# A change to a kernel

A Trainium2 kernel in raw Bass. Each change is traced through the code before it is run; then its result is given, and at the end why.

## The inputs

From the reference program:

~~~python
D_MODEL = 1024
BATCH = 1
SEQ = 1024
DEPTH = 1
CTX_LEN = 256
GRID_W = 64
ROPE_BASE = 10000.0
NORM_EPS = 1e-6
DA_HEADS = 4
DA_QK_DIM = 64
DA_V_DIM = 2 * DA_QK_DIM
DA_WIDTH = DA_HEADS * DA_V_DIM
Q_BLOCK = 128
GLA_HEADS = 4
GLA_K_DIM = 64
GLA_V_DIM = 128
GLA_WIDTH = GLA_HEADS * GLA_V_DIM
GLA_GATE_RANK = 16
GLA_GATE_TAU = 16.0
GLA_CHUNK = 64
MIX_WIDTH = DA_WIDTH + GLA_WIDTH
IN_PROJ_SIZES = (DA_HEADS * 2 * DA_QK_DIM, DA_HEADS * 2 * DA_QK_DIM, DA_WIDTH,
                 GLA_HEADS * GLA_K_DIM, GLA_HEADS * GLA_K_DIM, GLA_WIDTH, GLA_WIDTH,
                 GLA_GATE_RANK, GLA_GATE_RANK)
IN_PROJ_DIM = sum(IN_PROJ_SIZES)
N_GROUPS = 4
EXPERTS_PER_GROUP = 8
N_EXPERTS = N_GROUPS * EXPERTS_PER_GROUP
TOP_K = 2
EXPERT_HIDDEN = 512
DISPATCH_BLOCK = 128
D_RNN = 1024
RNN_BLOCKS = 8
RNN_BLOCK_W = D_RNN // RNN_BLOCKS
CONV_W = 4
LRU_C = 8.0
N_HEADS = 8
QK_NOPE = 128
QK_ROPE = 64
QK_DIM = QK_NOPE + QK_ROPE
V_DIM = 128
Q_LORA = 256
KV_LORA = 256
def setup_inputs(seed=0):
    out = dict(first_inputs(seed))
    for name, value in second_inputs(seed + 1).items():
        if name != "x":
            out[name + "_2"] = value
    return out
def setup_inputs(seed=0):
    import zlib
    import numpy as np
    out = dict(_drawn_inputs(seed))
    spreads = {}
    factors = {'norm_mix_g': 3.309,
     'norm_ffn_g': 3.288,
     'da_lambda': 6.051,
     'da_subln_g': 3.209,
     'gla_gate_b': 2.945,
     'gla_norm_g': 5.729,
     'router_group_b': 8.0,
     'router_expert_b': 4.739,
     'lru_ba_2': 46.541,
     'lru_bx_2': 33.235,
     'q_norm_g_2': 4.217,
     'qk_norm_q_g_2': 3.609,
     'qk_norm_k_g_2': 4.458,
     'router_bg_2': 13.088,
     'router_be_2': 4.722}
    for name, (base, spread) in spreads.items():
        noise = np.random.default_rng([zlib.crc32(name.encode()), seed]).standard_normal(out[name].shape)
        drawn = base * np.exp(spread * noise) if base else spread * noise
        out[name] = jnp.asarray(drawn.astype(out[name].dtype))
    for name, factor in factors.items():
        out[name] = (out[name] * factor).astype(out[name].dtype)
    return out
~~~

## The kernel

This version passes the check below. Parts that the changes do not touch are left out, as marked.

~~~python
from contextlib import ExitStack
import numpy as np
import concourse.bass as bass
from concourse import mybir
P = 128
F32 = mybir.dt.float32
F32R = mybir.dt.float32r
I32 = mybir.dt.int32
U32 = mybir.dt.uint32
ALU = mybir.AluOpType
ACT = mybir.ActivationFunctionType
AX_X = mybir.AxisListType.X
BANK = 512
D = 1024
KD = D // P
T = 1024
TT = T // P
# ... lines 18 to 20 left out
        self.eng, self.sem, self.n, self.base = eng, sem, 0, 0
# ... lines 22 to 33 left out
        self.nc, self.ctx, self.stage_sems = nc, ctx, []
        self.first, self.early = ExitStack(), ExitStack()
    def sem(self, name):
        s = self.nc.alloc_semaphore(name)
        self.stage_sems.append(s)
        return s
# ... lines 40 to 43 left out
    def keep(self, name, shape, dt=F32):
        return self.ctx.enter_context(self.nc.sbuf_tensor(name, shape, dt))
    def keep_early(self, name, shape, dt=F32):
        return self.early.enter_context(self.nc.sbuf_tensor(name, shape, dt))
    def keep_first(self, name, shape, dt=F32):
# ... lines 49 to 51 left out
    core.ident = core.keep("ident", [P, P])
    core.eps = core.keep("eps", [P, 1])
    core.ones = core.keep("ones", [P, P])
    core.chunk_incl = core.keep("chunk_incl", [P, P])
    core.chunk_suffix = core.keep("chunk_suffix", [P, P])
    core.before = core.keep("before", [P, P])
    core.causal = core.keep("causal", [P, P])
def column_rows(inp):
    rows = lambda a: a.rearrange("(n p) -> n p", p=P)
# ... lines 61 to 89 left out
    w_loaded = [core.sem(f"open_w_loaded{k}") for k in range(KD)]
# ... lines 91 to 107 left out
        sb = lambda name, shape: ctx.enter_context(nc.sbuf_tensor("open_" + name, shape, F32, side="right"))
        slab = sb("slab", [P, KD, RUN])
# ... lines 110 to 115 left out
        ps = ctx.enter_context(nc.psum_tensor("open_ps", [P, BANKS, BANK], F32))
# ... lines 117 to 121 left out
            def _(sp):
                def load_rows(j):
                    for label, r in rows_at[j][0]:
                        at = (at1, at2)[j][label]
                        sp.dma_start(flat[j][at, :], r).then_inc(v_loaded[j], 16)
                load_rows(0)
                for k in range(KD):
                    sp.dma_start(slab[:, k], w[:, k, 0:RUN]).then_inc(w_loaded[k], 16)
                for i, (rows, _, _) in enumerate(tiles):
                    sp.dma_start(xt[:, i], rows).then_inc(x_loaded[i], 16)
                load_rows(1)
# ... lines 133 to 286 left out
def pair(core, ctx, name, shape, side="left"):
    return [ctx.enter_context(core.nc.sbuf_tensor(f"{name}_{part}", shape, F32R, side=side)) for part in ("high", "low")]
# ... lines 289 to 292 left out
        p, k, toks = at
        return self.parts[k // self.each][p, k % self.each, toks]
def low_part(nc, low, x, high):
    return nc.vector.tensor_tensor(low, x, high.bitcast(F32), ALU.subtract)
def split_matmuls(nc, dst, terms):
    for k, (a_high, a_low, b_high, b_low) in enumerate(terms):
        nc.tensor.matmul(dst, a_high, b_low, start=(k == 0), stop=False)
        nc.tensor.matmul(dst, a_low, b_high, start=False, stop=False)
        last = nc.tensor.matmul(dst, a_high, b_high, start=False, stop=(k == len(terms) - 1))
    return last
def feature_major(rows, kd=KD):
    return rows.rearrange("p (k q) -> p q k", k=kd)
def linear(core, name, h, kc, tokens, w, out, features_first, n_slabs, tail=0, S=512):
# ... lines 306 to 308 left out
    BUF = 4
    assert per % 2 == 0 and (2 * per) % BUF == 0
    wv = w.rearrange("(k p) n -> p k n", p=P)
    split_h = not isinstance(h, list)
    chunk = max(1, kc // 4)
    PARTS = kc // chunk
# ... lines 315 to 317 left out
    w_loaded = [core.sem(f"{name}_w_loaded{b}") for b in range(2)]
    w_high = core.sem(f"{name}_w_high")
    w_split = core.sem(f"{name}_w_split")
    summed = core.sem(f"{name}_summed")
    copied = [core.sem(f"{name}_copied_act"), core.sem(f"{name}_copied_dve")]
    stored = [core.sem(f"{name}_stored{b}") for b in range(BUF)]
    turns = n_slabs // 2
    total = n_slabs * per + (per if tail else 0)
    with ExitStack() as ctx:
        raw = ctx.enter_context(nc.sbuf_tensor(f"{name}_slab", [P, 2, chunk, S], F32))
        high, low = pair(core, ctx, f"{name}_w", [P, 2, kc, S])
        hh, hl = pair(core, ctx, f"{name}_h", [P, kc, tokens]) if split_h else h
        stage = ctx.enter_context(nc.sbuf_tensor(f"{name}_stage", [P, BUF, BANK], F32))
        ps = ctx.enter_context(nc.psum_tensor(f"{name}_ps", [P, BUF, BANK], F32))
        with nc.Block() as block:
# ... lines 333 to 386 left out
            def copy_item(eng, copy, turn, n, width):
                eng.wait_ge(summed, turn * (2 * per) + (2 * per + n + 1))
                eng.wait_ge(stored[n % BUF], (turn * (2 * per // BUF) + (n // BUF + 1)) * 16)
                width = BANK if features_first else width
                copy(stage[:, n % BUF, 0:width], ps[:, n % BUF, 0:width]).then_inc(copied[n % 2], 1)
            @block.scalar
            def _(act):
# ... lines 394 to 396 left out
                def high_slab(turn, b, width):
                    act.wait_ge(summed, turn * (2 * per) + (b + 1) * per)
                    for i in range(PARTS):
                        act.wait_ge(w_loaded[i % 2], (turn * PARTS + (b * (PARTS // 2) + i // 2 + 1)) * 16)
                        nc.scalar.copy(high[:, b, i * chunk:(i + 1) * chunk, 0:width], raw[:, i % 2, :, 0:width]) \
                            .then_inc(w_high, 1)
                def items(turn, b, s, width, then=None):
                    for j in range(per):
# ... lines 405 to 410 left out
                        if features_first:
                            f, th = j // (tokens // BANK), j % (tokens // BANK)
                            dst = out[bass.ds(s * S + f * P, P), th * BANK:(th + 1) * BANK]
                        else:
                            dst = out[j * P:(j + 1) * P, bass.ds(s * S, width)]
                        act.dma_start(dst, stage[:, n % BUF, 0:BANK if features_first else width]) \
                            .then_inc(stored[n % BUF], 16)
                for i in range(PARTS):
                    act.wait_ge(w_loaded[i % 2], 16 * (i // 2 + 1))
                    nc.scalar.copy(high[:, 0, i * chunk:(i + 1) * chunk, 0:S], raw[:, i % 2, :, 0:S]).then_inc(w_high, 1)
                    if split_h:
                        for k in range(i * chunk, (i + 1) * chunk):
                            nc.scalar.copy(hh[:, k], h[:, k]).then_inc(h_high, 1)
# ... lines 424 to 435 left out
                for b in range(BUF):
                    act.wait_ge(stored[b], 16 * (len(range(b, total, BUF)) + 1))
            @block.vector
            def _(dve):
                dve.sem_inc(copied[1], 2)
                dve.sem_inc(w_split, 2)
                def low_slab(turn, b, width):
                    for i in range(PARTS):
                        part = slice(i * chunk, (i + 1) * chunk)
                        dve.wait_ge(w_high, turn * (2 * PARTS) + (b * PARTS + i + 1))
                        low_part(nc, low[:, b, part, 0:width], raw[:, i % 2, :, 0:width],
                                 high[:, b, part, 0:width]).then_inc(w_split, 1)
                def items(turn, b, width, then=None):
# ... lines 449 to 454 left out
                for i in range(PARTS):
                    part = slice(i * chunk, (i + 1) * chunk)
                    dve.wait_ge(w_high, i + 1)
                    low_part(nc, low[:, 0, part, 0:S], raw[:, i % 2, :, 0:S], high[:, 0, part, 0:S]).then_inc(w_split, 1)
                    if split_h:
                        for k in range(i * chunk, (i + 1) * chunk):
                            dve.wait_ge(h_high, k + 1)
                            low_part(nc, hl[:, k], h[:, k], hh[:, k]).then_inc(h_split, 1)
                low_slab(0, 1, S)
                items(0, 0, S)
                if turns > 1:
                    items(0, 1, S, (1, 0, S))
                    if turns > 2:
                        with dve.Fori(0, turns - 2) as it:
                            items(it + 1, 0, S, (it + 1, 1, S))
                            items(it + 1, 1, S, (it + 2, 0, S))
                    items(turns - 1, 0, S, (turns - 1, 1, S))
# ... lines 472 to 478 stand in the diff
    core.v1, core.at1 = place_columns(core, "v1", tables[0])
    core.v2, core.at2 = place_columns(core, "v2", tables[1])
    core.mods = core.keep_early("mods", [P, 2, 2 * KD])
    core.mix_scale = core.keep_early("mix_scale", [P, 2, KD])
    core.cond = core.keep_early("cond", [P, KD, LANE])
    core.pick_wide = core.keep_early("pick_wide", [P, P])
    with ExitStack() as ctx:
        n_ctx = inp["ctx"].shape[1] // P
        hT = pair(core, ctx, "h1T", [P, KD, (n_ctx + TT) * P])
        shift = [core.mods[:, j, 0:KD] for j in range(2)]
        tiles = [(inp["ctx"][0, i * P:(i + 1) * P, :], core.mix_scale[:, 1], shift[1]) for i in range(n_ctx)]
# ... lines 490 to 496 stand in the diff
    nc = core.nc
    NK = proj.shape[0]
    KT = NK // P
    CT = KT - TT
    SCALE = DA_DIM ** -0.5
    with ExitStack() as ctx:
        sb = lambda n, s, d=F32: ctx.enter_context(nc.sbuf_tensor("da_" + n, s, d))
# ... lines 504 to 529 left out
        with ExitStack() as c2:
            s2 = lambda n, s, d=F32: c2.enter_context(nc.sbuf_tensor("da_" + n, s, d))
# ... lines 532 to 537 left out
            ps = [c2.enter_context(nc.psum_tensor(f"da_s{m}", [P, 3 * BANK], F32)) for m in range(2)]
            ps_t = c2.enter_context(nc.psum_tensor("da_t", [P, BANK], F32))
            ps_o = c2.enter_context(nc.psum_tensor("da_ops", [P, DA_H, DA_V], F32))
            with nc.Block() as block:
                @block.sync
                def _(sp):
                    sp.wait_ge(zero_ready, 1)
                    for rows in beyond_rows:
                        n = rows.shape[0] // P
                        sp.dma_start(rows.rearrange("(j p) n -> p j n", p=P),
                                     zero[:].unsqueeze(1).broadcast_to([P, n, D])).then_inc(zeros_stored, 16)
                    sp.wait_ge(zeros_stored, 16 * len(beyond_rows))
                @block.gpsimd
                def _(pool):
                    nc.gpsimd.memset(zero[:], 0.0).then_inc(zero_ready, 1)
                @block.tensor
                def _(pe):
# ... lines 555 to 570 left out
                    def copied(u, gi):
# ... lines 572 to 684 left out
def turn_normed(core, name, o, sums, g, mix):
    nc = core.nc
    H = o.shape[2]
    high, low = mix
# ... lines 689 to 691 left out
    with ExitStack() as ctx:
        ps = ctx.enter_context(nc.psum_tensor(f"{name}_ps", [P, 3, BANK], F32))
        src = lambda i: ps[:, i % 3].rearrange("p (h t) -> p h t", h=H)
        toks = lambda i: slice(i * P, (i + 1) * P)
        with nc.Block() as block:
            @block.scalar
            def _(act):
                nc.scalar.activation(sums[:, 1], sums[:, 0], ACT.Sqrt, scale=1.0 / P, bias=core.eps[:]).then_inc(rooted, 1)
                for i in range(TT):
                    act.wait_ge(turned, i + 1)
                    nc.scalar.activation(high[:, :, toks(i)], src(i), ACT.Identity, scale=g[:, 0:1]).then_inc(high_done, 1)
                act.wait_ge(high_done, TT)
            @block.tensor
            def _(pe):
                for i in range(TT):
                    pe.wait_ge(scaled, i + 1)
                    if i >= 3:
                        pe.wait_ge(low_done, i - 2)
                    for h in range(H):
                        last = nc.tensor.transpose(ps[:, i % 3, h * P:(h + 1) * P], o[:, i, h], core.ident[:])
                    last.then_inc(turned, 1)
# ... lines 713 to 730 left out
def diff_prepare(core, inp, proj, qT, kT, v, lam4, lam, neglam, g, CT, KT, mod_rows):
# ... lines 732 to 734 left out
    x_in = [core.sem(f"dap_x_in{b}") for b in range(XB)]
    v_in = core.sem("dap_v_in")
    small_in = core.sem("dap_small_in")
# ... lines 738 to 750 left out
    STEPS = CHUNKS * PAIRS
    WB = 4
# ... lines 753 to 762 left out
    with ExitStack() as ctx:
        sb = lambda n, s, d=F32: ctx.enter_context(nc.sbuf_tensor("dap_" + n, s, d))
        x = sb("x", [P, XB, 2 * W])
        slab = sb("ada_slab", [P, WB, 2, D])
# ... lines 767 to 774 left out
        ps = ctx.enter_context(nc.psum_tensor("dap_ps", [P, 2, 2 * BANK], F32))
        ps_a = ctx.enter_context(nc.psum_tensor("dap_ada", [P, 2, BANK], F32))
        ps_r = ctx.enter_context(nc.psum_tensor("dap_ada_row", [P, BANK], F32))
        psl = ctx.enter_context(nc.psum_tensor("dap_psl", [P, BANK], F32))
        with nc.Block() as block:
# ... lines 780 to 875 left out
            def _(act):
                act.wait_ge(lam_sum, 1)
                nc.scalar.activation(lam[:, 2:4], lam[:, 0:2], ACT.Exp).then_inc(lam_exp, 1)
                for i in range(STEPS):
# ... lines 880 to 890 left out
                    if j >= 1 and i % PAIRS < 2:
                        h = i % PAIRS
                        act.wait_ge(row_done, 2 * (j - 1) + h + 1)
                        nc.scalar.copy(made[:, j - 1, h * BANK:(h + 1) * BANK], ps_r[0:1, :]).then_inc(row_taken, 1)
                act.wait_ge(q_copied, TT)
            @block.tensor
            def _(pe):
                pe.wait_ge(lam_ready, 1)
                nc.tensor.matmul(psl[:, 0:1], core.ones[0:1, :], lam[:, 5:6], start=True, stop=True).then_inc(lam_wide, 1)
                def turn(i):
                    if i >= 2:
                        pe.wait_ge(k_copied, i - 1)
                    if i >= CT + 2:
                        pe.wait_ge(q_copied, i - CT - 1)
                    if i < CT:
                        pe.wait_ge(x_in[i % XB], 16 * (i // XB + 1))
                        src = x
                    else:
                        pe.wait_ge(rot, i - CT + 1)
# ... lines 910 to 914 left out
                def conditions(i):
# ... lines 916 to 919 left out
                    for h in range(2):
                        for k in range(k0, k0 + 2):
                            lane = slice(k % LANES * LANE, (k % LANES + 1) * LANE)
# ... lines 923 to 925 left out
                def wide_row(j, h):
                    part = slice(h * BANK, (h + 1) * BANK)
# ... lines 928 to 931 left out
                    nc.tensor.matmul(ps_r[:], core.ones[0:1, :], bias[:, j, part], start=False, stop=True).then_inc(row_done, 1)
# ... lines 933 to 942 left out
def rope_tables():
    n_freq, grid = 16, 64
    inv = np.power(np.float32(10000.0), -np.arange(n_freq, dtype=np.float32) / n_freq).astype(np.float32)
    tok = np.arange(T)
    pos = np.stack([tok // grid, tok % grid], -1).astype(np.float32)
    ang = (pos[:, :, None] * inv).astype(np.float32).reshape(T, 2 * n_freq)
# ... lines 949 to 955 stand in the diff
    C0 = 3 * 512
    HK = GLA_H * GLA_K
    HV = GLA_H * GLA_V
    with ExitStack() as ctx:
        sb = lambda n, s, d=F32: ctx.enter_context(nc.sbuf_tensor("gla_" + n, s, d))
        qd = sb("q_dec", [P, TT, 2, 2, P])
        ki = sb("k_inv", [P, TT, 2, 2, P])
        state = sb("state", [P, KT, 2, 2, 2, GLA_V])
        decay = sb("decay", [P, KT, 2, 2, 2])
# ... lines 965 to 979 stand in the diff
        b_done = core.sem("gla_b_done")
        exp_done = core.sem("gla_exp_done")
# ... lines 982 to 986 left out
        with ExitStack() as c2:
            s2 = lambda n, s, d=F32: c2.enter_context(nc.sbuf_tensor("gla_" + n, s, d))
# ... lines 989 to 996 stand in the diff
            gates = s2("gates", [P, 2, 2 * HK])
            eb = s2("eb", [P, 2, 2, 2, P])
# ... lines 999 to 1012 stand in the diff
                    for i in range(KT):
                        if i >= RING:
# ... lines 1015 to 1029 stand in the diff
                    nc.gpsimd.memset(lrT[:], 1.0)
                    nc.gpsimd.memset(w2[:], 0.0)
                    nc.gpsimd.tensor_tensor(after[:, 0], core.chunk_suffix[:], core.ident[:], ALU.subtract)
                    nc.gpsimd.tensor_tensor(after[:, 1], core.chunk_incl[:], core.ident[:], ALU.subtract) \
# ... lines 1034 to 1053 stand in the diff
                        pe.wait_ge(g_ready, i + 1)
                        if i >= 1:
                            pe.wait_ge(exp_done, i)
                        x = gates[:, i % 2]
                        for d, incl in enumerate((core.chunk_incl, core.chunk_suffix)):
                            for c in range(2):
                                nc.tensor.matmul(ps_b[:, (2 * d + c) * P:(2 * d + c + 1) * P],
                                                 x[:, d * HK + c * P:d * HK + (c + 1) * P], incl[:], start=True, stop=True)
                            last = nc.tensor.matmul(ps_k[:, d * HK:(d + 1) * HK], after[:, d], x[:, d * HK:(d + 1) * HK],
# ... lines 1063 to 1071 stand in the diff
                    def chunk_states(i):
                        pe.wait_ge(ke_ready, i + 1)
                        if i >= 1:
                            pe.wait_ge(ds_copied, i)
                        for d in range(2):
                            for c in range(2):
                                for odd in range(2):
                                    for s in range(2):
                                        rows, r, h = slice(64 * s, 64 * s + 64), 64 * odd, 2 * c + odd
                                        last = nc.tensor.matmul(ps_s[r:r + 64, s, d, c, :],
# ... lines 1082 to 1100 stand in the diff
                    def log_gate(i):
                        act.wait_ge(z_done, i + 1)
                        if i >= 1:
                            act.wait_ge(g_ready, i)
                        ch.link(nc.scalar.activation(az[:], ps_z[:], ACT.Abs))
                        ch.link(nc.scalar.activation(az[:], az[:], ACT.Exp, scale=-1.0))
                        nc.scalar.activation(az[:], az[:], ACT.Ln, bias=1.0).then_inc(ln_done, 1)
                    def exponentials(i):
                        b = i % 2
                        act.wait_ge(b_done, i + 1)
                        if i >= 2:
                            act.wait_ge(qk_used, i - 1)
                        flat = lambda x: x.rearrange("p d c t -> p (d c t)")
                        nc.scalar.activation(flat(eb[:, b]), ps_b[:], ACT.Exp, scale=1.0 / GLA_TAU)
                        nc.scalar.activation(flat(enb[:, b]), ps_b[:], ACT.Exp, scale=-1.0 / GLA_TAU)
# ... lines 1116 to 1135 stand in the diff
                            dve.wait_ge(b_done, i - 1)
                        V.scalar_tensor_tensor(gates[:, i % 2], ps_z[:], 0.0, az[:], ALU.min, ALU.subtract).then_inc(g_ready, 1)
# ... lines 1138 to 1143 stand in the diff
                        V.tensor_tensor(ke[:, b], k_rows, ek[:, b], ALU.mult).then_inc(ke_ready, 1)
                        dve.wait_ge(qk_turned, i + 1)
                        if i >= CT:
# ... lines 1147 to 1158 left out
                    def advance(before, after):
                        (t0, s0), (t1, s1) = before, after
                        for c in range(2):
                            ch.mark(V.scalar_tensor_tensor(state[:, t1, s1, 0, c], state[:, t0, s0, 0, c],
                                                           decay[:, t1, s1, 0, c:c + 1], state[:, t1, s1, 0, c],
# ... lines 1164 to 1176 stand in the diff
                            for s in range(2):
                                m = 2 * i + s
# ... lines 1179 to 1194 left out
        high, low = pair(core, right, "mixT_gla", [P, GLA_H, T], side="right")
# ... lines 1196 to 1198 left out
        with ExitStack() as c2:
            s2 = lambda n, s, d=F32: c2.enter_context(nc.sbuf_tensor("gla_" + n, s, d))
# ... lines 1201 to 1208 left out
            toks = lambda n: slice(tile_of(n) * P, (tile_of(n) + 1) * P)
# ... lines 1210 to 1327 left out
                def _(pool):
                    pool.wait_ge(silu_done, 1)
                    for n in range(TT):
                        pool.wait_ge(scaled, n + 1)
                        rows = o[:, n % OB].rearrange("p h d -> p (h d)")
                        nc.gpsimd.tensor_tensor(rows, rows, gr[:, tile_of(n)], ALU.mult).then_inc(gated, 1)
                    pool.wait_ge(gated, TT)
# ... lines 1335 to 1337 left out
    def __init__(self, core, ctx, name, G, rt, side="left"):
        sb = lambda n, s, d=F32: ctx.enter_context(core.nc.sbuf_tensor(f"{name}_{n}", s, d, side=side))
# ... lines 1340 to 1367 left out
def residual_norm(core, name, hT, w, x, gate, out, gain, shift, rows_out, router, choice, rt, w_pair=None, late=()):
# ... lines 1369 to 1371 left out
    wv = w.rearrange("(k p) n -> p k n", p=P)
    RB, XB, HB = 3, 3, 2
    w_in = [core.sem(f"{name}_w_in{b}") for b in range(RB)]
    x_in = [core.sem(f"{name}_x_in{b}") for b in range(XB)]
    small_in = core.sem(f"{name}_small_in")
    gain_in = core.sem(f"{name}_gain_in")
    late_in = core.sem(f"{name}_late_in")
    w_high, w_split = core.sem(f"{name}_w_high"), core.sem(f"{name}_w_split")
# ... lines 1380 to 1382 left out
    summed, rooted = core.sem(f"{name}_summed"), core.sem(f"{name}_rooted")
# ... lines 1384 to 1388 left out
    stored = [core.sem(f"{name}_stored{b}") for b in range(XB)]
    h_stored = [core.sem(f"{name}_h_stored{b}") for b in range(HB)]
    high, low = hT
    with ExitStack() as ctx:
        sb = lambda n, s, d=F32: ctx.enter_context(nc.sbuf_tensor(f"{name}_{n}", s, d))
        raw = sb("raw", [P, RB, D])
# ... lines 1395 to 1403 left out
        ps = ctx.enter_context(nc.psum_tensor(f"{name}_ps", [P, 2, 2 * BANK], F32))
        ps_t = ctx.enter_context(nc.psum_tensor(f"{name}_ps_t", [P, 2 * BANK], F32))
        ps_l = ctx.enter_context(nc.psum_tensor(f"{name}_ps_l", [P, 2, BANK], F32))
# ... lines 1407 to 1636 left out
    SLOTS, OVER, STEPS = rt.slots, rt.over, rt.steps
# ... lines 1638 to 1645 left out
        sb = lambda n, s, d=F32: ctx.enter_context(nc.sbuf_tensor(f"{name}_{n}", s, d))
# ... lines 1647 to 1668 left out
        ps_r = ctx.enter_context(nc.psum_tensor(f"{name}_ps_r", [P, TT, E], F32))
# ... lines 1670 to 1673 left out
            def _(sp):
                weights.load_first(sp)
            @block.gpsimd
            def _(pool):
                weights.clear_tokens(nc)
# ... lines 1679 to 1692 left out
            def _(act):
                act.wait_ge(shifted, 1)
                nc.scalar.activation(gx[:], gx[:], ACT.Exp).then_inc(exp_done, 1)
                act.wait_ge(shifted, 2)
                nc.scalar.activation(dd[:, :, 1], dd[:, :, 0], ACT.Exp).then_inc(exp_done, 1)
# ... lines 1698 to 1759 left out
    RAW, PARTS = 6, 6
# ... lines 1761 to 1764 left out
        self.raw = ctx.enter_context(core.nc.sbuf_tensor(f"{name}_raw", [P, self.RAW, self.chunk], F32))
# ... lines 1766 to 1803 left out
    HK = KD // 2
    PARTS, RAW, CHUNK = weights.PARTS, weights.RAW, weights.chunk
    assert rt.slots == P and F == BANK and E % 2 == 0
    x_loaded = [core.sem(f"{name}_x_loaded{b}") for b in range(2)]
    w_loaded, raw = weights.loaded, weights.raw
    w_high = core.sem(f"{name}_w_high")
    w_split = core.sem(f"{name}_w_split")
# ... lines 1811 to 1822 left out
    stored = [core.sem(f"{name}_stored{b}") for b in range(2)]
    with ExitStack() as ctx:
        sb = lambda n, s, d=F32: ctx.enter_context(nc.sbuf_tensor(f"{name}_{n}", s, d))
        w_h, w_l = pair(core, ctx, f"{name}_w", [P, PARTS, CHUNK])
        rows = [sb(f"rows{b}", [P, 1], I32) for b in range(2)]
# ... lines 1828 to 2069 left out
    stored = [core.sem(f"{name}_stored{b}") for b in range(2)]
    with ExitStack() as ctx:
        sb = lambda n, s, d=F32: ctx.enter_context(nc.sbuf_tensor(f"{name}_{n}", s, d))
        rows = [sb(f"rows{b}", [P, 1], I32) for b in range(2)]
# ... lines 2074 to 2078 left out
        hT = sb("hT", [P, KF, P])
# ... lines 2080 to 2292 left out
    w_loaded = core.sem(f"{name}_w_loaded")
# ... lines 2294 to 2304 left out
    stored = core.sem(f"{name}_stored")
    store_seen = core.sem(f"{name}_store_seen")
    with ExitStack() as ctx:
        sb = lambda n, s, d=F32: ctx.enter_context(nc.sbuf_tensor(f"{name}_{n}", s, d))
        gu, dn = sb("gu", [P, KD, 2, F]), sb("dn", [P, KF, D])
        rows, x, xT = sb("rows", [P, 1], I32), sb("x", [P, D]), sb("xT", [P, KD, P])
# ... lines 2311 to 2322 left out
            def _(sp):
                def load(j):
                    sp.wait_ge(stored, j * 16 + 16)
                    e = sp.value_load(rt.block_e[0:1, bass.ds(j, 1)], min_val=0, max_val=E - 1)
                    for dst, src in ((gu[:, :, 0, :], gate_v), (gu[:, :, 1, :], up_v), (dn[:], down_v)):
                        sp.dma_start(dst, src[bass.ds(e, 1)].rearrange("e p k n -> p (e k) n")).then_inc(w_loaded, 16)
                ahead.load(sp)
                each_in_use(sp, load)
            @block.gpsimd
            def _(pool):
                def gather(j):
                    pool.wait_ge(stored, j * 16 + 16)
                    nc.gpsimd.tensor_copy(rows[:], rt.row_tok[:, bass.ds(j + E0, 1)]).then_inc(rows_named, 1)
                    pool.wait_ge(rows_named, j + 1)
                    pool.sem_inc(rows_seen, 1)
                    pool.indirect_dma_start(out=x[:], out_offset=None, in_=xn_rows,
                                            in_offset=bass.IndirectOffsetOnAxis(ap=rows[:, 0:1], axis=0)) \
                        .then_inc(x_loaded, 16)
                each_in_use(pool, gather)
# ... lines 2342 to 2422 left out
            def _(pool):
                for i in range(TT):
                    if i >= YB:
                        pool.wait_ge(y_used, i - YB + 1)
                    for z in range(2):
                        pool.indirect_dma_start(out=y[i % YB][z][:], out_offset=None, in_=y_rows,
                                                in_offset=bass.IndirectOffsetOnAxis(ap=rt.dest[:, i, z:z + 1], axis=0)) \
                            .then_inc(y_in[i % YB], 16)
# ... lines 2431 to 2447 left out
            def _(dve):
                for i in range(TT):
                    dve.wait_ge(weighted, i + 1)
                    rr = r[:, i % XB]
                    nc.vector.scalar_tensor_tensor(rr, y[i % YB][1][:], rt.weight[:, i, 1:2], rr, ALU.mult, ALU.add) \
                        .then_inc(y_used, 1)
                    dve.wait_ge(y_used, i + 1)
                    dve.wait_ge(ahead.loaded[i // (TT // 2)], 16)
                    nc.vector.tensor_tensor(rr, rr, xt[:, i], ALU.add).then_inc(added, 1)
# ... lines 2457 to 2794 left out
            def _(pool):
                for b in range(2):
                    last = nc.gpsimd.memset(xp[b][:, 0:CONV - 1], 0.0)
                last.then_inc(padded, 1)
# ... lines 2799 to 3417 left out
def merged_product(core, name, o, oT, w, aT, gT, mT):
# ... lines 3419 to 3433 left out
    with ExitStack() as ctx:
# ... lines 3435 to 3438 left out
        ps = ctx.enter_context(nc.psum_tensor(f"{name}_ps", [P, 2, 2 * BANK], F32))
        halves = [slice(h * BANK, (h + 1) * BANK) for h in range(2)]
        with nc.Block() as block:
# ... lines 3442 to 3458 left out
                def part(c, h, k):
                    dst, b, toks = ps[:, c % 2, halves[h]], c % BUF, halves[h]
                    nc.tensor.matmul(dst, w_h[:, b, k], o_l[:, k, toks], start=(k == 0), stop=False)
                    nc.tensor.matmul(dst, w_l[:, b, k], o_h[:, k, toks], start=False, stop=False)
                    return nc.tensor.matmul(dst, w_h[:, b, k], o_h[:, k, toks], start=False, stop=(k == KD - 1))
# ... lines 3464 to 3504 left out
            def _(pool):
                for c in range(KD):
                    pool.wait_ge(a_in[c % BUF], 16 * (c // BUF + 1))
                    pool.wait_ge(ga_done, c + 1)
                    nc.gpsimd.tensor_tensor(a[:, c % BUF], a[:, c % BUF], ga[:], ALU.mult).then_inc(a_gated, 1)
            @block.vector
            def _(dve):
# ... lines 3512 to 3521 left out
                for c in range(KD):
# ... lines 3523 to 3530 left out
                    low_part(nc, mT[1][:, c], a[:, b], mT[0][:, c]).then_inc(merged, 1)
# ... lines 3532 to 3537 left out
def mixer2(core, inp, x3, s, x4, xn, router, new_choice, rt):
    nc = core.nc
    with ExitStack() as ctx:
        raw = ExitStack()
        qnT = raw.enter_context(nc.sbuf_tensor("qnT", [P, MLA_H, T], F32, side="right"))
# ... lines 3543 to 3560 left out
def second_block(core, inp, x3, s, x4, xn, y, out):
    nc = core.nc
    with ExitStack() as ctx:
# ... lines 3564 to 3567 left out
        F = inp["exp_w1_2"].shape[3]
# ... lines 3569 to 3587 left out
def program(nc, inp, out):
    n_ctx = inp["ctx"].shape[1]
    def scratch(name, shape):
# ... lines 3591 to 3599 stand in the diff
        mix_da = pair(core, right, "mixT_da", [P, DA_H, T], side="right")
# ... lines 3601 to 3607 stand in the diff
        x1, x3, x4 = (scratch(f"x{i}", (T, D)) for i in (1, 3, 4))
        xn1, xn2 = scratch("xn1", (T, D)), scratch("xn2", (T, D))
        s = {name: scratch(name, shape) for name, shape in (
# ... lines 3611 to 3631 left out
~~~

## The check

Each version is built for the chip and then run in the instruction-level simulator with its race detector on. The run must end, and the outputs must be finite and agree with the reference within bounds. A version can fail by a data race, a semaphore race, a deadlock, NaN or inf, wrong values, a read of memory that it has not written, or a refusal by the build. The simulator fills memory that was never written with NaN and refuses most reads of bytes that still belong to an earlier tile.

## Change 1, to the kernel above

~~~diff
--- before.py
+++ after.py
@@ -472,7 +472,137 @@
                 items(turns - 1, 1, S, (turns, 0, tail) if tail else None)
                 if tail:
                     items(turns, 0, tail)
-def in_projection(core, inp, proj):
+def mixer_inputs(core, hT, n_ctx, w, proj, low_rank):
+    nc = core.nc
+    S, BUF, PARTS = BANK, 4, 4
+    CHUNK = KD // PARTS
+    KT = n_ctx + TT
+    R = w.shape[1] - 6 * S
+    WHOLE, SECOND = slice(0, S), slice(S // 2, S)
+    latent = [(i, WHOLE) for i in range(n_ctx, KT)]
+    every = [(i, WHOLE) for i in range(KT)]
+    slabs = [latent, every, every, [(i, SECOND) for i in range(n_ctx)] + latent, every, latent]
+    items = [(s, i, cols) for s, of_slab in enumerate(slabs) for i, cols in of_slab]
+    ends = [sum(len(x) for x in slabs[:s + 1]) for s in range(len(slabs))]
+    starts = [0] + ends[:-1]
+    LOW_RANK_AT = starts[-1]
+    blocks = [slice(t, min(t + BANK, KT * P)) for t in range(0, KT * P, BANK)]
+    wv = w.rearrange("(k p) n -> p k n", p=P)
+    w_loaded = [core.sem(f"inproj_w_loaded{b}") for b in range(2)]
+    w_high, w_split = core.sem("inproj_w_high"), core.sem("inproj_w_split")
+    r_loaded = core.sem("inproj_r_loaded")
+    r_summed, r_copied, r_stored = core.sem("inproj_r_summed"), core.sem("inproj_r_copied"), core.sem("inproj_r_stored")
+    summed = core.sem("inproj_summed")
+    copied = [core.sem("inproj_copied_act"), core.sem("inproj_copied_dve")]
+    stored = [core.sem(f"inproj_stored{b}") for b in range(BUF)]
+    hh, hl = hT
+    with ExitStack() as ctx:
+        sb = lambda n, sh: ctx.enter_context(nc.sbuf_tensor(f"inproj_{n}", sh, F32))
+        raw = sb("slab", [P, 2, CHUNK, S])
+        high, low = pair(core, ctx, "inproj_w", [P, 2, KD, S])
+        r_w = sb("r_w", [P, KD, R])
+        r_out = sb("r_out", [P, BANK])
+        stage = sb("stage", [P, BUF, BANK])
+        ps = ctx.enter_context(nc.psum_tensor("inproj_ps", [P, BUF, BANK], F32))
+        ps_r = ctx.enter_context(nc.psum_tensor("inproj_ps_r", [P, BANK], F32))
+        with nc.Block() as block:
+            @block.sync
+            def _(sp):
+                for s in range(len(slabs)):
+                    for i in range(PARTS):
+                        n = s * PARTS + i
+                        if n >= 2:
+                            sp.wait_ge(w_split, n - 1)
+                        sp.dma_start(raw[:, i % 2], wv[:, i * CHUNK:(i + 1) * CHUNK, s * S:(s + 1) * S]) \
+                            .then_inc(w_loaded[i % 2], 16)
+                    if s == 1:
+                        sp.dma_start(r_w[:], wv[:, :, 6 * S:6 * S + R]).then_inc(r_loaded, 16)
+            @block.tensor
+            def _(pe):
+                def part(n, k):
+                    s, i, cols = items[n]
+                    toks = slice(i * P, (i + 1) * P)
+                    dst = ps[:, n % BUF, 0:cols.stop - cols.start]
+                    a_h, a_l = hh[:, k, toks], hl[:, k, toks]
+                    b_h, b_l = high[:, s % 2, k, cols], low[:, s % 2, k, cols]
+                    nc.tensor.matmul(dst, a_h, b_l, start=(k == 0), stop=False)
+                    nc.tensor.matmul(dst, a_l, b_h, start=False, stop=False)
+                    return nc.tensor.matmul(dst, a_h, b_h, start=False, stop=(k == KD - 1))
+                def low_ranks():
+                    pe.wait_ge(r_loaded, 16)
+                    for k in range(KD):
+                        for n, part_of_h in enumerate((hl, hh)):
+                            for j, toks in enumerate(blocks):
+                                last = nc.tensor.matmul(ps_r[j * R:(j + 1) * R, 0:toks.stop - toks.start], r_w[:, k],
+                                                        part_of_h[:, k, toks].bitcast(F32), start=(k == 0 and n == 0),
+                                                        stop=(k == KD - 1 and n == 1))
+                    last.then_inc(r_summed, 1)
+                for i in range(PARTS):
+                    pe.wait_ge(w_split, i + 1)
+                    for n in range(BUF):
+                        for k in range(i * CHUNK, (i + 1) * CHUNK):
+                            last = part(n, k)
+                        if i == PARTS - 1:
+                            last.then_inc(summed, 1)
+                for n in range(BUF, len(items)):
+                    if n == LOW_RANK_AT:
+                        low_ranks()
+                    if n in starts:
+                        pe.wait_ge(w_split, PARTS * (starts.index(n) + 1))
+                    pe.wait_ge(copied[n % 2], (n - BUF) // 2 + 1)
+                    for k in range(KD):
+                        last = part(n, k)
+                    last.then_inc(summed, 1)
+            def copy_item(eng, copy, n):
+                width = items[n][2].stop - items[n][2].start
+                eng.wait_ge(summed, n + 1)
+                if n >= BUF:
+                    eng.wait_ge(stored[n % BUF], 16 * (n // BUF))
+                copy(stage[:, n % BUF, 0:width], ps[:, n % BUF, 0:width]).then_inc(copied[n % 2], 1)
+            @block.scalar
+            def _(act):
+                def high_slab(s):
+                    if s >= 2:
+                        act.wait_ge(summed, ends[s - 2])
+                    for i in range(PARTS):
+                        act.wait_ge(w_loaded[i % 2], 16 * (s * (PARTS // 2) + i // 2 + 1))
+                        nc.scalar.copy(high[:, s % 2, i * CHUNK:(i + 1) * CHUNK], raw[:, i % 2]).then_inc(w_high, 1)
+                high_slab(0)
+                high_slab(1)
+                for n, (s, i, cols) in enumerate(items):
+                    if n == starts[s] + len(slabs[s]) // 2 and 1 <= s < len(slabs) - 1:
+                        high_slab(s + 1)
+                    if n == LOW_RANK_AT + 1:
+                        act.wait_ge(r_summed, 1)
+                        for j, toks in enumerate(blocks):
+                            lane = slice(j * R, (j + 1) * R)
+                            nc.scalar.copy(r_out[lane, 0:toks.stop - toks.start], ps_r[lane, 0:toks.stop - toks.start])                                 .then_inc(r_copied, 1)
+                        act.wait_ge(r_copied, len(blocks))
+                        for j, toks in enumerate(blocks):
+                            act.dma_start(low_rank[:, toks], r_out[j * R:(j + 1) * R, 0:toks.stop - toks.start]).then_inc(r_stored, 16)
+                    if n % 2 == 0:
+                        copy_item(act, nc.scalar.copy, n)
+                    act.wait_ge(copied[n % 2], n // 2 + 1)
+                    act.dma_start(proj[i * P:(i + 1) * P, s * S + cols.start:s * S + cols.stop],
+                                  stage[:, n % BUF, 0:cols.stop - cols.start]).then_inc(stored[n % BUF], 16)
+                for b in range(BUF):
+                    act.wait_ge(stored[b], 16 * len(range(b, len(items), BUF)))
+                act.wait_ge(r_stored, 16 * len(blocks))
+            @block.vector
+            def _(dve):
+                def low_slab(s):
+                    for i in range(PARTS):
+                        dve.wait_ge(w_high, s * PARTS + i + 1)
+                        rows = slice(i * CHUNK, (i + 1) * CHUNK)
+                        low_part(nc, low[:, s % 2, rows], raw[:, i % 2], high[:, s % 2, rows]).then_inc(w_split, 1)
+                low_slab(0)
+                low_slab(1)
+                for n, (s, i, cols) in enumerate(items):
+                    if n == starts[s] + len(slabs[s]) // 2 and 1 <= s < len(slabs) - 1:
+                        low_slab(s + 1)
+                    if n % 2 == 1:
+                        copy_item(dve, nc.vector.tensor_copy, n)
+def in_projection(core, inp, proj, low_rank):
     nc = core.nc
     constants(core)
     tables = column_rows(inp)
@@ -490,7 +620,7 @@
         tiles += [(inp["x"][0, i * P:(i + 1) * P, :], core.mix_scale[:, 0], shift[0]) for i in range(TT)]
         opening(core, inp, tables, tiles, hT)
         core.end_stage()
-        linear(core, "inproj", hT, KD, (n_ctx + TT) * P, inp["w_in"][0], proj, False, 6, 32)
+        mixer_inputs(core, hT, n_ctx, inp["w_in"][0], proj, low_rank)
 DA_H, DA_DIM, DA_V = 4, 64, 128
 LAMBDA_INIT = 0.2
 def diff_attention(core, inp, proj, mix, beyond_rows, mod_rows):
@@ -949,7 +1079,7 @@
     return np.cos(ang).astype(np.float32), np.sin(ang).astype(np.float32)
 GLA_H, GLA_K, GLA_V, GLA_R, GLA_C = 4, 64, 128, 16, 64
 GLA_TAU = 16.0
-def gated_linear_attention(core, inp, proj, right):
+def gated_linear_attention(core, inp, proj, low_rank, right):
     nc = core.nc
     KT = proj.shape[0] // P
     CT = KT - TT
@@ -965,15 +1095,13 @@
         v = sb("v", [P, KT, HV])
         g = sb("gain", [P, 1])
         gr = sb("gr", [P, TT, HV])
-        lr_in = [core.sem(f"gla_x_in{b}") for b in range(4)]
+        x_in = [core.sem(f"gla_x_in{b}") for b in range(4)]
         small_in = core.sem("gla_small_in")
         v_in = core.sem("gla_v_in")
         gr_in = core.sem("gla_gr_in")
         prepared = core.sem("gla_prepared")
         own = core.sem("gla_dve")
         acts = core.sem("gla_act")
-        lr_turned = core.sem("gla_lr_turned")
-        lr_copied = core.sem("gla_lr_copied")
         z_done = core.sem("gla_z_done")
         ln_done = core.sem("gla_ln_done")
         g_ready = core.sem("gla_g_ready")
@@ -989,8 +1117,7 @@
             pt = lambda n: c2.enter_context(nc.psum_tensor("gla_" + n, [P, BANK], F32))
             RING = 4
             qk = s2("qk", [P, RING, 2 * HK])
-            lr = s2("lr", [P, RING, 2 * GLA_R])
-            lrT = s2("lrT", [GLA_R + 1, 2, P])
+            lrT = s2("lrT", [GLA_R + 1, 2, KT * P])
             w2 = s2("w2", [GLA_R + 1, 2, HK])
             after = s2("after", [P, 2, P])
             az = s2("az", [P, 2 * HK])
@@ -999,14 +1126,15 @@
             enb = s2("enb", [P, 2, 2, 2, P])
             ek = s2("ek", [P, 2, 2, HK])
             ke = s2("ke", [P, 2, 2, HK])
-            ps_l, ps_z, ps_b, ps_k, ps_q = pt("ps_l"), pt("ps_z"), pt("ps_b"), pt("ps_k"), pt("ps_q")
+            ps_z, ps_b, ps_k, ps_q = pt("ps_z"), pt("ps_b"), pt("ps_k"), pt("ps_q")
             ps_s = c2.enter_context(nc.psum_tensor("gla_ps_s", [P, 2, 2, 2, GLA_V], F32))
-            STEPS = KT + 3
-            loads = lambda i: 32 * (i // RING + 1)
+            STEPS = KT + 2
+            loads = lambda i: 16 * (i // RING + 1)
             with nc.Block() as block:
                 @block.sync
                 def _(sp):
                     sp.wait_ge(prepared, 1)
+                    sp.dma_start(lrT[0:GLA_R], low_rank.rearrange("(d r) t -> r d t", d=2)).then_inc(small_in, 16)
                     sp.dma_start(w2[0:GLA_R], inp["gla_gate_w2"][0].rearrange("d r n -> r d n")).then_inc(small_in, 16)
                     sp.dma_start(w2[GLA_R:GLA_R + 1], inp["gla_gate_b"]).then_inc(small_in, 16)
                     sp.dma_start(g[:], inp["gla_norm_g"].rearrange("o p -> p o")).then_inc(small_in, 16)
@@ -1015,15 +1143,14 @@
                             sp.wait_ge(ke_ready, i - RING + 1)
                             sp.wait_ge(qk_turned, i - RING + 1)
                         rows = proj[i * P:(i + 1) * P]
-                        sp.dma_start(lr[:, i % RING], rows[:, C0 + 2 * HK + 2 * HV:C0 + 2 * HK + 2 * HV + 2 * GLA_R]) \
-                            .then_inc(lr_in[i % RING], 16)
-                        sp.dma_start(qk[:, i % RING], rows[:, C0:C0 + 2 * HK]).then_inc(lr_in[i % RING], 16)
+                        lo = HK if i < CT else 0
+                        sp.dma_start(qk[:, i % RING, lo:2 * HK], rows[:, C0 + lo:C0 + 2 * HK]).then_inc(x_in[i % RING], 16)
                         if i == 1:
                             sp.dma_start(v[:], proj[:, C0 + 2 * HK:C0 + 2 * HK + HV].rearrange("(t p) n -> p t n", p=P)) \
                                 .then_inc(v_in, 16)
                     lo = C0 + 2 * HK + HV
                     sp.dma_start(gr[:], proj[CT * P:, lo:lo + HV].rearrange("(t p) n -> p t n", p=P)).then_inc(gr_in, 16)
-                    sp.wait_ge(small_in, 48)
+                    sp.wait_ge(small_in, 64)
                     sp.wait_ge(gr_in, 16)
                 @block.gpsimd
                 def _(pool):
@@ -1034,20 +1161,11 @@
                         .then_inc(prepared, 1)
                 @block.tensor
                 def _(pe):
-                    def turn_lr(i):
-                        pe.wait_ge(lr_in[i % RING], loads(i))
-                        if i >= 1:
-                            pe.wait_ge(lr_copied, i)
-                        for d in range(2):
-                            last = nc.tensor.transpose(ps_l[0:GLA_R, d * P:(d + 1) * P],
-                                                       lr[:, i % RING, d * GLA_R:(d + 1) * GLA_R], core.ident[:])
-                        last.then_inc(lr_turned, 1)
                     def gate_logits(i):
-                        pe.wait_ge(lr_copied, i + 1)
                         if i >= 1:
                             pe.wait_ge(g_ready, i)
                         for d in range(2):
-                            last = nc.tensor.matmul(ps_z[:, d * HK:(d + 1) * HK], lrT[:, d, :], w2[:, d, :],
+                            last = nc.tensor.matmul(ps_z[:, d * HK:(d + 1) * HK], lrT[:, d, i * P:(i + 1) * P], w2[:, d, :],
                                                     start=True, stop=True)
                         last.then_inc(z_done, 1)
                     def decays(i):
@@ -1063,9 +1181,10 @@
                                                     start=True, stop=True)
                         last.then_inc(b_done, 1)
                     def turn_qk(i):
+                        pe.wait_ge(x_in[i % RING], loads(i))
                         if i >= 1:
                             pe.wait_ge(qk_used, i)
-                        for c in range(4):
+                        for c in range(2 if i < CT else 0, 4):
                             last = nc.tensor.transpose(ps_q[:, c * P:(c + 1) * P], qk[:, i % RING, c * P:(c + 1) * P],
                                                        core.ident[:])
                         last.then_inc(qk_turned, 1)
@@ -1082,19 +1201,17 @@
                                                                 ke[rows, i % 2, d, h * GLA_K:(h + 1) * GLA_K],
                                                                 v[rows, i, h * GLA_V:(h + 1) * GLA_V], start=True, stop=True)
                         last.then_inc(ds_done, 1)
-                    pe.wait_ge(small_in, 48)
+                    pe.wait_ge(small_in, 64)
                     for n in range(STEPS):
                         if n < KT:
-                            turn_lr(n)
+                            gate_logits(n)
                         if 1 <= n < KT + 1:
-                            gate_logits(n - 1)
-                        if 2 <= n < KT + 2:
-                            decays(n - 2)
-                            turn_qk(n - 2)
-                        if n >= 3:
-                            if n == 3:
+                            decays(n - 1)
+                            turn_qk(n - 1)
+                        if n >= 2:
+                            if n == 2:
                                 pe.wait_ge(v_in, 16)
-                            chunk_states(n - 3)
+                            chunk_states(n - 2)
                 @block.scalar
                 def _(act):
                     ch = Chain(act, acts)
@@ -1116,20 +1233,15 @@
                         nc.scalar.activation(ek[:, b].rearrange("p d n -> p (d n)"), ps_k[:], ACT.Exp,
                                              scale=1.0 / GLA_TAU).then_inc(exp_done, 1)
                     for n in range(STEPS):
+                        if n < KT:
+                            log_gate(n)
                         if 1 <= n < KT + 1:
-                            log_gate(n - 1)
-                        if 2 <= n < KT + 2:
-                            exponentials(n - 2)
+                            exponentials(n - 1)
                 order_f = [(t, s) for t in range(KT) for s in range(2)]
                 @block.vector
                 def _(dve):
                     ch = Chain(dve, own)
                     V = nc.vector
-                    def copy_lr(i):
-                        dve.wait_ge(lr_turned, i + 1)
-                        if i >= 1:
-                            dve.wait_ge(z_done, i)
-                        V.tensor_copy(lrT[0:GLA_R].rearrange("r d t -> r (d t)"), ps_l[0:GLA_R, 0:2 * P]).then_inc(lr_copied, 1)
                     def gate(i):
                         dve.wait_ge(ln_done, i + 1)
                         if i >= 2:
@@ -1138,6 +1250,7 @@
                     def decayed(i):
                         b = i % 2
                         dve.wait_ge(exp_done, i + 1)
+                        dve.wait_ge(x_in[i % RING], loads(i))
                         if i >= 2:
                             dve.wait_ge(ds_done, i - 1)
                         k_rows = qk[:, i % RING, HK:2 * HK].unsqueeze(1).broadcast_to([P, 2, HK])
@@ -1164,13 +1277,11 @@
                                                            ALU.mult, ALU.add))
                     for n in range(STEPS):
                         if n < KT:
-                            copy_lr(n)
+                            gate(n)
                         if 1 <= n < KT + 1:
-                            gate(n - 1)
-                        if 2 <= n < KT + 2:
-                            decayed(n - 2)
-                        if n >= 3:
-                            i = n - 3
+                            decayed(n - 1)
+                        if n >= 2:
+                            i = n - 2
                             copy_states(i)
                             dve.wait_ge(ds_copied, i + 1)
                             dve.wait_ge(qk_used, i + 1)
@@ -3591,9 +3702,10 @@
         return nc.dram_tensor(f"scratch_{name}", shape, F32).ap()
     with ExitStack() as ctx:
         core = Core(nc, ctx)
-        proj = scratch("proj", (n_ctx + T, inp["w_in"].shape[2]))
+        proj = scratch("proj", (n_ctx + T, 6 * BANK))
+        low_rank = scratch("low_rank", (inp["w_in"].shape[2] - 6 * BANK, n_ctx + T))
         mod_rows = scratch("mod_rows", (4, D))
-        in_projection(core, inp, proj)
+        in_projection(core, inp, proj, low_rank)
         y1 = scratch("y1", (y_blocks(N_EXPERTS1, P) * P, D))
         y2 = scratch("y2", (y_blocks(N_EXPERTS2, P // 2) * P, D))
         right = ExitStack()
@@ -3601,7 +3713,7 @@
         diff_attention(core, inp, proj, mix_da, [y1[N_EXPERTS1 * P:, :], y2], mod_rows)
         core.end_stage()
         core.early.close()
-        mix_gla = gated_linear_attention(core, inp, proj, right)
+        mix_gla = gated_linear_attention(core, inp, proj, low_rank, right)
         core.end_stage()
         mix = [Joined([a, b], DA_H) for a, b in zip(mix_da, mix_gla)]
         core.gate_rows = core.keep_first("gate_rows", [P, 2, D])
~~~

### Trace

1. The hunks, in order.
- `mixer_inputs` is new. It has semaphores `inproj_*` (15 of them), SBUF `slab`, `inproj_w` pair, `r_w`, `r_out`, `stage`, PSUM `inproj_ps` (4 banks) and `inproj_ps_r` (1 bank).
- `in_projection` takes `low_rank` and calls `mixer_inputs` in place of `linear`.
- `gated_linear_attention` takes `low_rank`; `lr_in` becomes `x_in`; `lr_turned`, `lr_copied`, `lr` and `ps_l` go; `lrT` grows to `[17, 2, KT*P]`.
- `STEPS` becomes KT+2 and `loads` becomes 16 per turn; `small_in` totals 64; the q half of context `qk` is no longer loaded.
- PE, ACT and DVE loops shift by one step; `turn_qk` and `decayed` gain `x_in` waits.
- `program`: `proj` narrows to 3072 columns and `low_rank` is a new DRAM tensor.

2. Sizes. IN_PROJ_DIM = 512·3+256·2+512·2+32 = 3104, so R = 32. n_ctx = 2 and KT = 10. `slabs` have lengths 8, 10, 10, 10, 10, 8; `ends` = 8, 18, 28, 38, 48, 56; `starts` = 0, 8, 18, 28, 38, 48. `blocks` has widths 512, 512, 256. The low-rank outputs land at partitions 0, 32 and 64.

3. Can the weight ring overwrite a live slab? Load n goes to `raw[:, n % 2]` after `w_split >= n-1`, meaning load n-2 is split. The split follows `w_high`, so the ACT read is also over. `w_loaded[i % 2] >= 16*(s*2 + i//2 + 1)`: slab 2, part 3 needs 96, the sixth load on that semaphore, and load n+2 is issued only after load n has been consumed. One DMA is in flight per semaphore, so a partial count cannot satisfy the wait.

4. Does `high[:, s % 2]` get overwritten early? `act.wait_ge(summed, ends[s - 2])` holds slab 2 until summed 8, slab 5 until 38. `low` follows through `w_high`. PE at n=8 waits `w_split` 8, at 18 waits 12, at 48 waits 24. The counts match.

5. Deadlock among the three engines? `high_slab(s+1)` and `low_slab(s+1)` fall at n = 13, 23, 33, 43. At 13, ACT has already stored items through 12, so DVE has copied 11 and can enter `low_slab(2)`. Load 10 needs `w_split` 9, which DVE gives from part 0. Summed 8 needs only copies through item 3. PE at 18 waits 12, produced at 13. Each later turn has the same odd offset, and all inputs precede it.

6. Stage and PSUM ring. Item 4: PE waits `copied[0] >= 1`; item 5 `copied[1] >= 1`; item 55 `copied[1] >= 26`, which is item 51. The copy of item 4 waits `stored[0] >= 16`, of item 55 `stored[3] >= 208`, thirteen earlier items. The last waits ask 16·14 on each slot, and 56/4 = 14. The first four items accumulate in four separate banks, `start` only at k=0.

7. Low-rank matmuls. Three groups interleave in one bank `ps_r`, each with its own `start`. Would the second clear the first? The Trainium skill's PSUM page puts the zero region at bank × 32-partition quadrants written, and calls groups in different quadrants independent. Rows 0-31, 32-63 and 64-95 are separate quadrants, so no partial sum is lost. Both operands are fp32: `r_w` is F32 and the parts are bitcast. `hl` plus `hh` restores h, so values keep full precision.

8. The remaining low-rank path. `r_w` is issued after slab 1's loads and PE waits `r_loaded`. PE reaches `low_ranks()` at 48; ACT waits `r_summed` at 49, after which PE needs `copied` only for item 48, which waits on 44. ACT then waits `r_copied` 3, issues three DMAs, and ends on `r_stored` 48. Block 2 copies and stores only 256 columns, exactly what was written.

9. Which `proj` bytes stay unwritten? Context rows of columns 0-511 (attention q), 1536-1791 (GLA q) and 2560-3071 (output gate). The gate is read with `proj[CT * P:, lo:lo + HV]`, latent only. GLA q is skipped by `lo = HK if i < CT else 0`. `SECOND` writes columns 1792-2047, which the context loads read. Attention q is read in `diff_prepare`; its loads into `x [P, XB, 2 * W]` are left out. Printed lines show q work only from `i >= CT` (`q_copied` at CT+2), but whether a context load spans q cannot be decided here.

10. `lrT`. Pool memsets it to 1.0, `prepared` releases SP, the DMA writes rows 0-15, and PE waits `small_in` 64, covering all four loads. Row 16 stays 1.0 as the bias row. `(d r) t -> r d t` with d=2 matches the two 16-column ranks of the old transposes. `low_rank` was written in the earlier block, whose ACT waited all stores.

11. Removed waits. `lr_in` used to cover `qk`, with two DMAs per slot; now one DMA gives 16 and `turn_qk` and `decayed` both wait `loads(i)`: i=0 needs 16, i=9 needs 48 on slot 1. `lr_copied` protected `lrT`, now written once. `ps_z` is still guarded by `g_ready >= i`, and `gates` by `b_done >= i-1`.

12. GLA schedule by hand. n=0: z0, ln0, g0. n=1: PE needs `g_ready` 1, gives z1, b0 and turn 0; ACT gives ln1, exp0; DVE gives g1, ke0. n=2: PE needs `g_ready` 2, `exp_done` 1, `qk_used` 1, then `ke_ready` 1 and v; DVE `decayed(1)` needs exp 2, then states of 0. n=6: PE `chunk_states(4)` needs `ke_ready` 5 and `ds_copied` 4, both from DVE step 5. Last: n=10 ends decays(9), n=11 does `chunk_states(9)`. No cycle appears. SP at i=4 waits for ke 1 and turn 1, by which time v is issued.

13. For context, `turn_qk` transposes c=2,3 only, so the unloaded q half is never touched; the printed `if i >= CT:` comes directly after the `qk_turned` wait. Its body is hidden.

14. Space. The projection grows 1024 + 2048 = 3072 B per partition and uses 5 PSUM banks. GLA grows 9216 − 512 = 8704 B; its named tensors come to about 155 KB, plus 32 KB for `mix_da`, against 208 KiB, leaving roughly 25 KB for the small kept tables.

15. Weighing. No printed wait or index fails. The riskiest new access is the context q read of attention, whose lines are hidden; for GLA the line `lo = HK if i < CT else 0` closes the same question. The low-rank interleave is closed by the quadrant rule. A pass is the forecast, with a read of unwritten `proj` as the leading alternative.

Verdict before the run: it passes the check (chance of passing: 77 in 100).

### Result

The version passed the check. It also gave the right result on a Trainium2 chip.

## Why change 1 passed

A near version read memory that it had not written, or went out of bounds:

~~~text
RuntimeError: Attempt to read data for psum tensor inproj_ps_r (id: 5) accessed memory that's partially uninitialized
~~~

From that version to this one:

~~~diff
--- before.py
+++ after.py
@@ -575,6 +575,8 @@
                     if n == LOW_RANK_AT + 1:
                         act.wait_ge(r_summed, 1)
-                        nc.scalar.copy(r_out[0:len(blocks) * R], ps_r[0:len(blocks) * R]).then_inc(r_copied, 1)
-                        act.wait_ge(r_copied, 1)
+                        for j, toks in enumerate(blocks):
+                            lane = slice(j * R, (j + 1) * R)
+                            nc.scalar.copy(r_out[lane, 0:toks.stop - toks.start], ps_r[lane, 0:toks.stop - toks.start])                                 .then_inc(r_copied, 1)
+                        act.wait_ge(r_copied, len(blocks))
                         for j, toks in enumerate(blocks):
                             act.dma_start(low_rank[:, toks], r_out[j * R:(j + 1) * R, 0:toks.stop - toks.start]).then_inc(r_stored, 16)
~~~

The easiest place to break is the evacuation of `ps_r`. `blocks` splits 1280 tokens into widths 512, 512 and 256, and `low_ranks` writes `ps_r[j * R:(j + 1) * R, 0:toks.stop - toks.start]`. Partitions 0–63 therefore fill all 512 columns, while 64–95 fill only columns 0–255. The near version read `ps_r[0:len(blocks) * R]`, that is 96 partitions by 512 columns, and so took in 256 columns on partitions 64–95 that no matmul wrote. The message names `inproj_ps_r` as partially uninitialized. That reads of unwritten PSUM are refused comes from the check's text and this message.

This version copies per block with `r_out[lane, 0:toks.stop - toks.start]`, exactly the written widths. It then waits `r_copied` to `len(blocks)`, because three increments now come, and the stores use the same widths.

The three accumulation groups share one bank, and each opens with its own `start`. By the Trainium skill's PSUM page the cleared region is bank × written quadrants. Lanes 0–31, 32–63 and 64–95 are separate quadrants, so no partial sum is lost.

Of the new DRAM holes, the context q of GLA has a printed guard: `lo = HK if i < CT else 0` and `range(2 if i < CT else 0, 4)` skip the unwritten context q.

The trace in hindsight. No step's conclusion is false, but one clause of step 8 is too narrow as written: after `low_ranks()` PE needs `copied` not only for item 48, since items 49 to 55 wait for the copies of items 45 to 51. This makes no cycle, because `low_ranks()` comes before item 48 on PE and ACT has copied item 48 before it waits `r_summed`. Step 8 decided the real risk: "Block 2 copies and stores only 256 columns, exactly what was written", which is just where the near version broke. Step 15 ranked context q higher and did not mention this copy again. Steps 7 and 11 hold on a recount: three separate quadrants, and `loads(9)` = 48 on slot 1. Steps 9 and 13 each left a point open on left-out lines, and step 14 could not total the small kept tables. The pass settles in the simulator that no unwritten `proj` bytes reach a result, and that the build finds space; the chip run separately gave the right result.

To carry over. When results of unequal width are packed into partition lanes of one PSUM bank, check that the copy out reads each lane only over the columns its matmuls wrote, and that accumulation groups open in the bank at the same time, each with its own `start`, sit in separate 32-partition quadrants.
